# A change to a kernel

A Trainium2 kernel in raw Bass. Each change is traced through the code before it is run; then its result is given, and at the end why.

## The inputs

From the reference program:

~~~python
D_MODEL = 1024
BATCH = 1
SEQ = 256
DEPTH = 1
CHUNK = 64
N_META = 16
Q_BLOCK = 128
EPS = 1e-6
GLA_HEADS = 4
GLA_DK = 64
GLA_DV = 128
GLA_GATE_RANK = 16
GLA_TAU = 16.0
GLA_QK = GLA_HEADS * GLA_DK
GLA_VW = GLA_HEADS * GLA_DV
MLA_HEADS = 4
MLA_Q_RANK = 256
MLA_KV_RANK = 128
MLA_NOPE = 128
MLA_ROPE = 64
MLA_V = 128
MLA_OUT = MLA_HEADS * MLA_V
ROPE_BASE = 10000.0
D_MIX = GLA_VW + MLA_OUT
IN_WIDTHS = (GLA_QK, GLA_QK, GLA_VW, GLA_VW, GLA_GATE_RANK, MLA_Q_RANK, MLA_KV_RANK, MLA_ROPE)
D_IN = sum(IN_WIDTHS)
N_GROUPS = 8
EXPERTS_PER_GROUP = 8
N_EXPERTS = N_GROUPS * EXPERTS_PER_GROUP
TOP_K = 2
D_EXPERT = 512
MOE_BLOCK = 128
DEPTH_2 = 2
N_MEM = 256
N_MIXERS = 2
D_MIX_2 = D_MODEL
XA_HEADS = 4
XA_HEAD_DIM = D_MODEL // 16
D_XA = XA_HEADS * XA_HEAD_DIM
D_TOK = D_MIX_2 - D_XA
CONV_WIDTH = 3
ML_HEADS = 4
ML_HEAD_DIM = D_TOK // ML_HEADS
ML_CHUNK = 64
QK_CONV_WIDTH = 4
D_FF = 256 * int(math.ceil(8 * D_MODEL / 3 / 256))
LN_EPS = 1e-5
def setup_inputs(seed=0):
    out = dict(first_inputs(seed))
    for name, value in second_inputs(seed + 1).items():
        if name != "x":
            out[name + "_2"] = value
    return out
def setup_inputs(seed=0):
    import zlib
    import numpy as np
    out = dict(_drawn_inputs(seed))
    spreads = {}
    factors = {'gla_out_norm': 17.936,
     'mla_q_norm': 5.203,
     'mla_kv_norm': 6.314,
     'router_group_b': 33.719,
     'router_expert_b': 21.985,
     'head_norm_g_2': 29.938,
     'gla_b_a': 3.688,
     'ffn_norm': 7.242}
    for name, (base, spread) in spreads.items():
        noise = np.random.default_rng([zlib.crc32(name.encode()), seed]).standard_normal(out[name].shape)
        drawn = base * np.exp(spread * noise) if base else spread * noise
        out[name] = __import__('jax').numpy.asarray(drawn.astype(out[name].dtype))
    for name, factor in factors.items():
        out[name] = (out[name] * factor).astype(out[name].dtype)
    return out
~~~

## The kernel

This version passes the check below. Parts that the changes do not touch are left out, as marked.

~~~python
import numpy as np
from contextlib import ExitStack
import concourse.bass as bass
from concourse import mybir
F32 = mybir.dt.float32
I32 = mybir.dt.int32
ALU = mybir.AluOpType
ACT = mybir.ActivationFunctionType
AX = mybir.AxisListType
P = 128
D = 1024
KD = D // P
S = 256
TT = S // P
META = 16
L = S + META
# ... lines 17 to 22 left out
RANK, TAU = 16, 16.0
# ... lines 24 to 28 left out
NG, EG, NE, DE = 8, 8, 64, 512
SLOT = 32
FAR = 65536.0
QUAD = P // SLOT
# ... lines 33 to 36 left out
OVER_QUADS = -(-OVER_BLOCKS // QUAD)
OVER_AT = QUADS // 2
SLOTS = 8
XCHUNKS = 3 * NE
XH, XD = 4, 64
NM = 256
# ... lines 43 to 45 left out
FC = 256
NFC = FF // FC
# ... lines 48 to 67 left out
def rep(ap, n):
    return ap.unsqueeze(1).broadcast_to([ap.shape[0], n, ap.shape[1]])
# ... lines 70 to 74 left out
def counts(*names):
    return {name: n + 1 for n, name in enumerate(names)}
SCALE = float(NOPE + ROPE) ** -0.5
N_PARAMS = 22
WARM = 12
# ... lines 80 to 93 stand in the diff
        sem = K.sem
        self.ld = {n: sem("f_ld_" + n) for n in ("x0", "x1", "meta", "small", "params", "a", "lat", "k", "q", "v", "r", "out", "mem", "kv")}
        self.made, self.shown, self.masked = sem("f_made"), sem("f_shown"), sem("f_masked")
        self.turned, self.proj, self.gla, self.mla, self.mem, self.route = (
            sem("f_" + n) for n in ("turned", "proj", "gla", "mla", "mem", "route"))
        self.a_norm, self.a_proj, self.a_gla, self.a_mla, self.a_mem, self.a_route = (
            sem("f_a_" + n) for n in ("norm", "proj", "gla", "mla", "mem", "route"))
        self.v_u, self.v_ut, self.v_gla, self.v_mla, self.v_route = (sem("f_v_" + n) for n in ("u", "ut", "gla", "mla", "route"))
    def sync(self, sp):
        K, M, Y, ld, dram = self.K, self.M, self.Y, self.ld, self.dram
        w_in = dram["w_in"][0].rearrange("(k p) n -> p k n", p=P)
        wqb = dram["mla_w_qb"][0].rearrange("(k p) (h n) -> k p h n", p=P, h=MH)
        def params(dst, src):
            sp.dma_start(dst, src).then_inc(ld["params"], 16)
        for t in range(TT):
            sp.dma_start(K.h[:, t, :], dram["x"][0, t * P:(t + 1) * P, :]).then_inc(ld[f"x{t}"], 16)
        sp.dma_start(M.Wa[:, :, 0:ROPE], w_in[:, :, C_KR:C_KR + ROPE]).then_inc(ld["a"], 16)
        sp.dma_start(M.Wa[:, :, ROPE:ROPE + RANK], w_in[:, :, C_A:C_A + RANK]).then_inc(ld["a"], 16)
        sp.dma_start(M.Wlat[:, :, :], w_in[:, :, C_QL:C_QL + QR + KVR]).then_inc(ld["lat"], 16)
        sp.dma_start(M.Wk[:, :, :], w_in[:, :, C_K:C_K + GH * DK]).then_inc(ld["k"], 16)
        sp.dma_start(M.Wq[:, :, :], w_in[:, :, C_Q:C_Q + GH * DK]).then_inc(ld["q"], 16)
        sp.dma_start(M.Wv[:, :, :], w_in[:, :, C_V:C_V + GH * DV]).then_inc(ld["v"], 16)
# ... lines 116 to 126 left out
        sp.dma_start(M.Wr[:, :, :], w_in[:, :, C_R:C_R + GH * DV]).then_inc(ld["r"], 16)
        params(M.wr[:, :, 0:NG], dram["router_group_w"][0].rearrange("(p k) n -> p k n", k=KD))
        params(M.wr[:, :, NG:NG + NE], dram["router_expert_w"][0].rearrange("(p k) n -> p k n", k=KD))
        params(M.br[:, 0:NG], dram["router_group_b"][0].partition_broadcast(P))
        params(M.br[:, NG:NG + NE], dram["router_expert_b"][0].partition_broadcast(P))
        params(M.fng[:, :], dram["ffn_norm"][0].rearrange("(p k) -> p k", k=KD))
        sp.wait_ge(self.turned, 4)
        sp.dma_start(Y.mem[:, :, :], dram["mem_2"][0].rearrange("(t p) d -> p t d", p=P)).then_inc(ld["mem"], 16)
        sp.dma_start(K.wout[:, :, :], dram["w_out"][0].rearrange("(k p) n -> p k n", p=P)).then_inc(ld["out"], 16)
        sp.wait_ge(self.proj, PROJ["r"])
# ... lines 137 to 143 stand in the diff
                sp.wait_ge(self.mla, MLA["o"])
# ... lines 145 to 154 stand in the diff
        uS = M.uT
        us = M.uT[:, :, META:L]
        def group(o, lhs, rhs):
            for k in range(KD):
                i = pe.matmul(o, lhs(k), rhs(k), start=(k == 0), stop=(k == KD - 1))
            return i
# ... lines 161 to 175 left out
        pe.wait_ge(ld["a"], 32)
        pe.wait_ge(self.v_ut, 5)
        group(ps[0:ROPE + RANK, 5, 0:L], lambda k: M.Wa[:, k, :], lambda k: uS[:, k, :]).then_inc(self.proj, 1)
        pe.wait_ge(ld["lat"], 16)
        group(ps[:, 6, 0:L], lambda k: M.Wlat[:, k, QR:QR + KVR], lambda k: uS[:, k, :]).then_inc(self.proj, 1)
# ... lines 181 to 183 left out
        pe.wait_ge(ld["small"], 80)
# ... lines 185 to 188 left out
        pe.wait_ge(ld["k"], 16)
        group(ps[:, 2, 0:L], lambda k: M.Wk[:, k, 0:P], lambda k: uS[:, k, :]).then_inc(self.proj, 1)
        pe.wait_ge(self.made, 2)
        pe.wait_ge(self.a_proj, A_PROJ["sqkv"])
        pe.matmul(ps[:, 4, 0:L], M.inv128[:, :], M.sqkv[:, :], start=True, stop=True).then_inc(self.proj, 1)
# ... lines 194 to 209 left out
        for hh in range(MH):
# ... lines 211 to 224 left out
        for hh in range(MH):
# ... lines 226 to 251 left out
        pe.wait_ge(ld["mem"], 16)
        for t in range(TT):
# ... lines 254 to 256 left out
            i.then_inc(self.mem, 1)
        pe.wait_ge(ld["r"], 16)
# ... lines 259 to 264 left out
        for n, (b, lo) in enumerate(((3, 0), (3, S), (0, 0), (0, S))):
            for hh in range(GH):
                pair, par = divmod(hh, 2)
# ... lines 268 to 285 left out
        pe.wait_ge(self.made, 4)
        scores(0, lambda hh: (6 + hh // 2, (hh % 2) * S), META + P)
        pe.wait_ge(self.a_gla, A_GLA["att"])
# ... lines 289 to 299 stand in the diff
        for t in range(TT):
            for hh in range(GH):
                pair, par = divmod(hh, 2)
# ... lines 303 to 324 left out
        for hh in range(MH):
# ... lines 326 to 331 left out
        pe.wait_ge(ld["out"], 16)
        pe.wait_ge(self.v_gla, V_GLA["y"])
        for t in range(TT):
            for n in range(2):
                for k in range(4):
# ... lines 337 to 359 stand in the diff
        pe.matmul(ps[:, 5, 0:NE], K.earlier[:, :], M.hot[:, 0, :], start=True, stop=True)
        pe.matmul(ps[:, 5, NE:2 * NE], K.earlier[:, :], M.hot[:, 1, :], start=True, stop=False)
        pe.matmul(ps[:, 5, NE:2 * NE], K.ones[:, :], M.hot[:, 0, :], start=False, stop=True)
        pe.matmul(ps[:, 5, 2 * NE:3 * NE], K.ones[:, :], M.hot[:, 0, :], start=True, stop=False)
        pe.matmul(ps[:, 5, 2 * NE:3 * NE], K.ones[:, :], M.hot[:, 1, :], start=False, stop=True).then_inc(self.route, 1)
        values(1)
# ... lines 366 to 375 stand in the diff
                    i = pe.matmul(ps[:, 7, x * 256:(x + 1) * 256], Y.memT[:, k, x * P:(x + 1) * P], Y.wv1[:, k, :],
                                  start=(k == 0), stop=(k == KD - 1))
        i.then_inc(self.mem, 1)
    def blocks(self, pe):
        K, M, ps = self.K, self.M, self.ps
        pe.wait_ge(self.v_route, V_ROUTE["cmp"])
        pe.matmul(ps[0:1, 7, 0:OVER_QUADS * QUAD], K.ones[0:NE, 0:1], M.cmp[:, :], start=True, stop=True).then_inc(self.route, 1)
    def scalar(self, a):
        K, M, Y, ps, ld, dram = self.K, self.M, self.Y, self.ps, self.ld, self.dram
        def copy(dst, src, sem, **kw):
            a.activation(dst, src, ACT.Copy, **kw).then_inc(sem, 1)
        two = lambda b, n: ps[:, b:b + 2, 0:n]
        a.dma_start(M.hM[:, :], dram["meta_tokens"]).then_inc(ld["meta"], 16)
        a.dma_start(M.mixg[:, :], dram["mix_norm"][0].rearrange("(k p) -> p k", p=P), allow_slow_non_contiguous=True).then_inc(ld["meta"], 16)
# ... lines 390 to 393 left out
        for t in range(TT):
            a.wait_ge(ld[f"x{t}"], 16)
            K.ac(a, a.activation(M.junk[:, :], K.h[:, t, :], ACT.Square, scale=D ** -0.5, accum_out=M.ss[:, t:t + 1]))
            root(M.rs[:, t:t + 1], M.ss[:, t:t + 1], P).then_inc(self.a_norm, 1)
        a.wait_ge(ld["meta"], 32)
# ... lines 399 to 404 left out
        for dst, src in small:
            a.dma_start(dst, src, allow_slow_non_contiguous=True).then_inc(ld["small"], 16)
# ... lines 407 to 409 left out
        a.wait_ge(self.proj, PROJ["kv"])
        a.activation(M.sqkv[:, :], ps[:, 6, 0:L], ACT.Square).then_inc(self.a_proj, 1)
        a.wait_ge(self.proj, PROJ["ql"])
        a.activation(M.sqql[:, :, :], ps[:, 7, :].rearrange("p (m t) -> p m t", m=2), ACT.Square).then_inc(self.a_proj, 1)
# ... lines 414 to 454 left out
        for t in range(TT):
            a.wait_ge(self.mem, t + 1)
# ... lines 457 to 462 left out
        for qt in range(TT):
            for hh in range(MH):
# ... lines 465 to 467 left out
                src = ps[:, 6 + hh // 2, (hh % 2) * S:(hh % 2) * S + META + P] if qt == 0 else ps[:, (1, 2, 4, 5)[hh], 0:L]
# ... lines 469 to 484 left out
        for n in range(2):
            a.activation(M.rinv[:, 2 * n:2 * n + 2, :], M.rinv[:, 2 * n:2 * n + 2, :], ACT.Exp, scale=-0.5).then_inc(self.a_gla, 1)
        a.wait_ge(self.mla, MLA["o"])
        copy(M.yT[:, 4:8, :], ps[:, 1:3, :].rearrange("p b (h t) -> p (b h) t", h=2), self.a_mla)
        for t in range(TT):
# ... lines 490 to 510 stand in the diff
    def vector(self, v):
        K, M, ps, ld = self.K, self.M, self.ps, self.ld
# ... lines 513 to 520 left out
        for t in range(TT):
            v.wait_ge(self.a_norm, t + 1)
            c(v.reciprocal(M.rs[:, t:t + 1], M.rs[:, t:t + 1]))
            v.tensor_scalar(K.u[:, t, :], K.h[:, t, :], M.rs[:, t:t + 1], None, ALU.mult).then_inc(self.v_u, 1)
# ... lines 525 to 543 left out
        v.wait_ge(ld["params"], 16 * N_PARAMS)
# ... lines 545 to 570 left out
        for par in range(2):
# ... lines 572 to 581 left out
        for par in range(2):
# ... lines 583 to 587 left out
        for n in range(NCH):
            v.wait_ge(self.gla, GLA["u1"] if n < 2 else GLA["u3"])
# ... lines 590 to 619 left out
        for n in range(2):
            v.wait_ge(self.a_gla, A_GLA["rinv"] + n)
            v.wait_ge(self.v_gla, V_GLA["or0"] + n)
# ... lines 623 to 646 stand in the diff
        def first_hot(out, val, top):
            c(v.tensor_tensor(M.tmp8[:, :, :], val, G8(top, EG), ALU.is_ge))
            c(v.tensor_tensor(M.tmp8[:, :, :], M.tmp8[:, :, :], M.i8[:, :, :], ALU.mult))
            c(v.tensor_reduce(M.t1[:, :], M.tmp8[:, :, :], AX.X, ALU.min))
            c(v.tensor_tensor(out, M.i8[:, :, :], G8(M.t1[:, :], EG), ALU.is_equal))
        first_hot(M.gh[:, :, :], gl, M.t0[:, :])
# ... lines 653 to 658 left out
        c(v.scalar_tensor_tensor(out=M.sel[:, :, :], in0=M.h1[:, :, :], scalar=-BIG, in1=M.sel[:, :, :], op0=ALU.mult, op1=ALU.add))
        c(v.tensor_reduce(M.m2[:, :], M.sel[:, :, :], AX.X, ALU.max))
        v.tensor_tensor(M.ee[:, :], M.m2[:, :], M.m1[:, :], ALU.subtract).then_inc(self.v_route, 1)
        first_hot(M.h2[:, :, :], M.sel[:, :, :], M.m2[:, :])
        for t in range(TT):
            for dst, one in ((M.x1, M.h1), (M.x2, M.h2)):
# ... lines 665 to 671 stand in the diff
        c(v.reciprocal(K.gate[:, 0, :], M.t0[:, :]))
        c(v.tensor_tensor(K.gate[:, 1, :], K.gate[:, 0, :], M.ee[:, :], ALU.mult))
        v.wait_ge(self.route, ROUTE["rank"])
        rank = ps[:, 5, 0:2 * NE].rearrange("p (t e) -> p t e", t=TT)
        v.tensor_tensor(M.pos[:, :, :], rank, rep(M.e32[:, :], TT), ALU.add)
        v.tensor_scalar(M.hot[:, :, :], rank, float(SLOT), FAR, ALU.is_ge, ALU.mult)
# ... lines 678 to 683 left out
        K, M = self.K, self.M
# ... lines 685 to 692 left out
    def bounds(self, v):
        K, M, ps = self.K, self.M, self.ps
# ... lines 695 to 707 left out
        v.tensor_scalar(M.cmp[:, :], K.iota[0:NE, 0:OVER_QUADS * QUAD], M.ecol[:, 0:1], None, ALU.is_ge).then_inc(self.v_route, 1)
    def table(self, v):
        K, M, ps = self.K, self.M, self.ps
# ... lines 711 to 713 left out
        K, M = self.K, self.M
# ... lines 715 to 731 left out
        K.pc(g, g.affine_select(out=K.earlier[:, :], in_=K.ones[:, :], compare_op=ALU.is_gt, fill=0.0, base=0, pattern=[[1, P]],
                                channel_multiplier=-1))
# ... lines 734 to 763 left out
class Experts:
    def __init__(self, K, E, N, X, front):
        sem = K.sem
        self.front = front
        self.K, self.E, self.N, self.X, self.nc, self.ps = K, E, N, X, K.nc, K.ps
# ... lines 769 to 784 left out
    def sync(self, sp):
        K, E = self.K, self.E
        src = [K.dram["expert_w_" + kind][0].rearrange("e (p k) n -> e p (k n)", p=P) for kind in ("gate", "up", "down")]
# ... lines 788 to 810 left out
    def tensor(self, pe):
        K, E, N, ps = self.K, self.E, self.N, self.ps
# ... lines 813 to 849 left out
        def turn_hid():
            for f in range(4):
                i = pe.transpose(ps[:, 0, f * P:(f + 1) * P], E.hid[:, f::4], K.ident[:, :])
            return i
        def combine(x, t):
            for c in range(2):
# ... lines 856 to 861 stand in the diff
            gather().then_inc(self.x_mm, 1)
            if q:
                pe.wait_ge(self.mix_out, q)
# ... lines 865 to 872 left out
        for q in range(QUADS):
            at = 3 * QUAD * q
            if q == 0:
                pe.wait_ge(self.mix_out, 1)
            wait_four(at)
# ... lines 878 to 884 stand in the diff
            if q == 4:
                pe.wait_ge(self.ld_ln, 80)
                pe.wait_ge(self.front.v_route, V_ROUTE["table"])
                pe.transpose(ps[:, 7, 0:104], N.lnr[:, :], K.ident[0:104, 0:104])
                pe.transpose(ps[:, 7, 104:170], N.cqr[:, :], K.ident[0:66, 0:66]).then_inc(self.ln_mm, 1)
# ... lines 890 to 903 left out
                    combine_half(q % 2, m)
                return
            if q == 4:
# ... lines 907 to 913 stand in the diff
                pe.wait_ge(self.x_out, 2 * q + 4)
            combine(q % 2, 1).then_inc(self.c_mm, 1)
# ... lines 916 to 936 left out
    def scalar(self, a):
        K, E, N, ps, dram = self.K, self.E, self.N, self.ps, self.K.dram
# ... lines 939 to 944 left out
        for q in range(QUADS):
            at = 3 * QUAD * q
            a.wait_ge(self.spent, at + QUAD)
# ... lines 948 to 954 stand in the diff
                a.dma_start(N.lnr[8:56, :], dram["ln_g_2"].rearrange("l i (k p) -> (l i k) p", p=P)).then_inc(self.ld_ln, 16)
                a.dma_start(N.lnr[56:104, :], dram["ln_b_2"].rearrange("l i (k p) -> (l i k) p", p=P)).then_inc(self.ld_ln, 16)
# ... lines 957 to 959 left out
            if q == 4:
                a.wait_ge(self.ln_mm, 1)
                a.activation(N.lnT[:, :], ps[:, 7, 0:170], ACT.Copy).then_inc(self.ln_out, 1)
            a.wait_ge(self.h_mm, q + 1)
            a.activation(E.hT[:, :, :], ps[:, 0, :].rearrange("p (f n) -> p f n", f=4), ACT.Copy).then_inc(self.h_out, 1)
# ... lines 965 to 969 left out
            a.activation(E.y[:, :], ps[:, 2:4, :].rearrange("p b n -> p (b n)"), ACT.Copy).then_inc(self.y_out, 1)
            if q == OVER_AT - 1:
                x = q % 2
                used = self.over(a)
                with a.Fori(0, OVER_QUADS) as o:
                    with a.If(used > o * QUAD):
# ... lines 976 to 980 left out
                        a.activation(E.hT[:, :, :], ps[:, 0, :].rearrange("p (f n) -> p f n", f=4), ACT.Copy).then_inc(self.o_h_out, 1)
                        a.wait_ge(self.o_done, o + 1)
                        a.wait_ge(self.o_mix_out, o + 1)
                        a.activation(E.y[:, :], ps[:, 2:4, :].rearrange("p b n -> p (b n)"), ACT.Copy).then_inc(self.o_y, 1)
    def last_tail(self, a):
        K, E, N, ps = self.K, self.E, self.N, self.ps
        for m in range(2):
            cols = slice(m * 512, (m + 1) * 512)
            a.wait_ge(self.spent, XCHUNKS - 2 + 2 * m)
            a.activation(E.y[:, cols], ps[:, 2 + m, :], ACT.Copy).then_inc(self.y_out, 1)
# ... lines 991 to 999 left out
        K, E, N, ps = self.K, self.E, self.N, self.ps
# ... lines 1001 to 1086 left out
AT_FFN = [0, FPOS + 14, 2 * FPOS + 14, 3 * FPOS + 31]
# ... lines 1088 to 1094 left out
DB = {1: 0, 2: 1, 6: 2, 5: 3, 3: 4, 7: 5, 4: 6}
# ... lines 1096 to 1102 left out
def whole(K, M, E, N, X, Y, out):
    nc, ps, sem, dram, h = K.nc, K.ps, K.sem, K.dram, K.h
# ... lines 1105 to 1108 left out
    xs = {n: sem("x_" + n) for n in ("qx", "xs_mm", "xmax", "xp", "xt_mm", "xt_out", "xo_mm", "xo_out", "xy_mm", "xy_out")}
    cs = {n: sem("c_" + n) for n in ("gate", "pad", "b")}
    ls = {n: sem("l_" + n) for n in ("gates", "na", "lf", "em_in", "em", "row", "pad", "conv", "silu", "va", "og", "bc_mm", "col_mm",
                                     "col", "wt", "masked", "sc_mm", "pt", "num_mm", "hv", "hroot", "ogg", "y", "y_mm", "y_out")}
    front = Front(K, M, E, Y)
# ... lines 1114 to 1123 left out
    OUT_K = [3, 0, 1, 2]
    E, QE = CW - 1, QW - 1
    SC = XD ** -0.5
# ... lines 1127 to 1137 left out
    with nc.Block() as block:
# ... lines 1139 to 1176 left out
        def _(pe):
# ... lines 1178 to 1190 left out
            def ffn(n, j):
                at, t0, t1 = AT_FFN[n], slice(0, P), slice(P, S)
                def product(c, p):
                    bank, lo = GU[p]
                    bank += 4 if c % 2 == 0 else 0
                    for which in range(2):
                        i = at + 2 * c + which
                        w, m = w8(i), N.sums[:, sum_slot(n, 2 * c + which), :, :].rearrange("p j (k f) -> p j k f", k=4)
                        for k in range(4):
# ... lines 1200 to 1203 left out
                            mm = pe.matmul(ps[:, bank, lo + which * P:lo + (which + 1) * P], a, b, start=(k == 0), stop=(k == 3))
# ... lines 1205 to 1221 left out
                def down(c, p):
# ... lines 1223 to 1227 left out
                    mm = pe.matmul(ps[:, DB[p], :], a, b, start=(c == 0), stop=(c == NFC - 1))
# ... lines 1229 to 1270 left out
            def group(i, bank):
                wait_chunk(pe, i)
                for f2 in range(2):
                    for k in range(KD):
                        mm = pe.matmul(ps[:, bank, f2 * S:(f2 + 1) * S], w8(i)[:, k, f2 * P:(f2 + 1) * P], N.xT[:, k, :],
                                       start=(k == 0), stop=(k == KD - 1))
                mm.then_inc(s["spent"], 1)
            def tile_group(i, bank, t):
                if t == 0:
                    wait_chunk(pe, i)
                for f2 in range(2):
                    for k in range(KD):
                        mm = pe.matmul(ps[:, bank, f2 * S + t * P:f2 * S + (t + 1) * P], w8(i)[:, k, f2 * P:(f2 + 1) * P],
                                       N.xT[:, k, t * P:(t + 1) * P], start=(k == 0), stop=(k == KD - 1))
                return mm
            def scores(layer):
# ... lines 1287 to 1294 stand in the diff
                for n in range(TT * XH):
                    for m in range(2):
                        i = pe.transpose(ps[:, 4 + n // 2, ((n % 2) * 2 + m) * P:((n % 2) * 2 + m + 1) * P],
                                         X.xp[:, n, m * P:(m + 1) * P], K.ident[:, :])
                i.then_inc(xs["xt_mm"], 1)
            def attend(layer):
                pe.wait_ge(xs["xt_out"], layer + 1)
                for n in range(TT * XH):
                    t, hh = divmod(n, XH)
                    for m in range(2):
                        mm = pe.matmul(ps[:, 4, n * XD:(n + 1) * XD], X.xpT[:, n, m, :], K.memv[:, layer, m, hh * XD:(hh + 1) * XD],
                                       start=(m == 0), stop=(m == 1))
                mm.then_inc(xs["xo_mm"], 1)
            def turn_o(layer):
                pe.wait_ge(xs["xo_out"], layer + 1)
# ... lines 1310 to 1312 left out
                i.then_inc(xs["xy_mm"], 1)
            def out_part(at, n, t, m):
                for k2 in range(2):
                    mm = pe.matmul(yb(t, m), X.mixT[:, 2 * OUT_K[n] + k2, t * P:(t + 1) * P], w2(at + n)[:, k2, m * 512:(m + 1) * 512],
                                   start=(n == 0 and k2 == 0), stop=(n == 3 and k2 == 1))
                if t == 1 and m == 1:
                    mm.then_inc(s["spent"], 1)
                elif n == 3:
                    mm.then_inc(s["bank"], 1)
            def out_memory(at, layer):
                wait_chunk(pe, at)
                pe.wait_ge(xs["xy_out"], layer + 1)
# ... lines 1325 to 1366 left out
            def lstm():
# ... lines 1368 to 1394 left out
                for hh in range(HH):
                    mm = pe.matmul(ps[:, 6 + hh // 2, (hh % 2) * S:(hh % 2 + 1) * S], X.rowsel[:, hh, :], X.Mr[:, :],
# ... lines 1397 to 1403 left out
                def token_group(i, bank):
                    wait_chunk(pe, i)
                    for t in range(TT):
                        for k in range(KD):
                            mm = pe.matmul(ps[:, bank, t * FC:(t + 1) * FC], N.xT[:, k, t * P:(t + 1) * P], w8(i)[:, k, :],
# ... lines 1409 to 1418 left out
                PART = [(0, 1, 0), (2, 1, 64), (3, 4, 0), (5, 4, 64)]
# ... lines 1420 to 1422 left out
                for st in range(TT):
                    for hh in range(HH):
                        o = ps[:, 4 + hh // 2, (hh % 2) * S:(hh % 2 + 1) * S] if st == 0 else ps[:, 6, hh * P:(hh + 1) * P]
                        A, B, lo = PART[hh]
# ... lines 1427 to 1429 left out
                        mm = pe.matmul(o, kb[:, st * P:(st + 1) * P], qb[:, st * P:S], start=False, stop=True)
# ... lines 1431 to 1434 left out
                for t in range(TT):
                    for hh in range(HH):
                        o = ps[:, 4 + 2 * t + hh // 2, (hh % 2) * 256:(hh % 2) * 256 + HD + 1]
                        for st in range(t + 1):
                            mm = pe.matmul(o, X.wt[:, st, hh, t * P:(t + 1) * P], X.va[:, st, hh, :], start=(st == 0), stop=(st == t))
# ... lines 1440 to 1467 left out
        def _(a):
# ... lines 1469 to 1480 left out
            def spread(j, t):
                a.wait_ge(s["turned"], 4 * j + 2 * t + 2)
                for k in range(4):
                    src = ps[:, 2 * t + 1, k * P:(k + 1) * P]
# ... lines 1485 to 1518 left out
            def exps(layer):
                a.wait_ge(xs["xmax"], layer + 1)
                for n in range(TT * XH):
                    a.activation(X.xp[:, n, :], ps[:, 4 + n // 2, (n % 2) * NM:(n % 2 + 1) * NM], ACT.Exp, bias=X.xmx[:, n:n + 1],
                                 scale=SC, accum_out=X.xsum[:, n:n + 1]).then_inc(xs["xp"], 1)
# ... lines 1524 to 1579 left out
        def _(v):
# ... lines 1581 to 1597 left out
            def spread(j, t):
                v.wait_ge(s["turned"], 4 * j + 2 * t + 1)
                for k in range(4):
                    src = ps[:, 2 * t, k * P:(k + 1) * P]
# ... lines 1602 to 1779 left out
                    weight_sums(2, 0)
                    weight_sums(2, 1)
                merged(n, j + 1, 0.5 / ALPHA, at + FPOS)
# ... lines 1783 to 1790 stand in the diff
                v.tensor_scalar(X.xmx[:, :], X.xmx[:, :], -SC, None, ALU.mult).then_inc(xs["xmax"], 1)
            def attended(layer):
                v.wait_ge(xs["xp"], TT * XH * (layer + 1))
                c(v.reciprocal(X.xsum[:, :], X.xsum[:, :]))
                v.wait_ge(xs["xo_mm"], layer + 1)
                v.tensor_tensor(X.xo[:, :, :].rearrange("p t (h e) -> p (t h) e", h=XH),
                                ps[:, 4, :].rearrange("p (n e) -> p n e", e=XD), mid(X.xsum[:, :], XD), ALU.mult).then_inc(xs["xo_out"], 1)
            def turned_out(layer):
                v.wait_ge(xs["xy_mm"], layer + 1)
                v.tensor_copy(X.mixT[:, 6:8, :], ps[:, 5, :].rearrange("p (m t) -> p m t", m=2)).then_inc(xs["xy_out"], 1)
# ... lines 1801 to 1960 left out
def place(nc, into, prefix, at, end, **shapes):
    for name, (shape, dt) in shapes.items():
        into.tiles[name] = nc.alloc_sbuf_tensor_at(prefix + name, list(shape), dt, offset=at)
        at += -(-int(np.prod(shape[1:])) * 4 // 32) * 32
        assert at <= end, (name, at - end)
    return at
def f(*shape):
    return (shape, F32)
def network(nc, dram, out):
    K = Kit()
    K.nc, K.dram = nc, dram
    with ExitStack() as ctx:
        K.sem = lambda name: ctx.enter_context(nc.semaphore(name))
        K.vc, K.ac, K.pc = Chain(K.sem("v_chain")), Chain(K.sem("a_chain")), Chain(K.sem("p_chain"))
        K.ps = ctx.enter_context(nc.psum_tensor("banks", [P, 8, 512], F32))
        base = -(-nc.sbuf_base // 32) * 32
        size = (nc.sbuf_usable_end - base) // 128 * 128
        ctx.enter_context(nc.sbuf_tensor("arena", [P, size // 4], F32))
# ... lines 1979 to 1985 stand in the diff
        at = place(nc, K, "k_", at, end, gate=f(P, 2, TT), slot=f(P, 2, TT), slotq=f(P, QUADS, 2 * TT),
                   table=((1, OVER_QUADS * QUAD + 1), I32))
        work = place(nc, E, "e_", at, end, fng=f(P, KD))
        A = end - SLOTS * 16384
        T = [A + n * 16384 for n in range(SLOTS)]
        place(nc, E, "e_", A, end, W=f(P, SLOTS, 4 * D))
        place(nc, X, "x_", A, T[4], ring=f(P, RING, KD * FC))
        low = place(nc, K, "k_", work, A, u=f(P, TT, D))
        E.arrived = [K.sem(f"e_arrived{n}") for n in range(SLOTS)]
        M.fng = E.fng
        place(nc, M, "p_", T[0], T[1], Wk=f(P, KD, GH * DK), Wq=f(P, KD, GH * DK))
        place(nc, M, "p_", T[1], T[2], Wa=f(P, KD, ROPE + RANK), Wlat=f(P, KD, QR + KVR))
        place(nc, M, "p_", T[2], T[3], Wv=f(P, KD, GH * DV))
        place(nc, M, "p_", T[3], T[4], Wr=f(P, KD, GH * DV))
        place(nc, K, "k_", T[4], T[6], wout=f(P, KD, D))
        place(nc, M, "p_", T[6], end, hM=f(META, D), uM=f(META, D), uT=f(P, KD, L), qT=f(P, 2, S), kT=f(P, 2, L), gx=f(P, 2, L), ge=f(P, 2, L),
              gl=f(P, 2, L), gb=f(P, 2, L), keep=f(P, 2, L))
        place(nc, M, "q_", T[0], T[1], kn=f(P, MH, L), qn=f(P, MH, S), vv=f(P, TT, MH * MV))
# ... lines 2004 to 2027 stand in the diff
        place(nc, M, "q_", k0, w4, junk2=f(P, D))
        place(nc, M, "p_", w5, A, rtq=f(P, 2, S), rtc=f(P, 2, S))
        place(nc, M, "q_", w2, w3, qr=f(ROPE + 1, MH, S))
        n0 = place(nc, E, "e_", low, A, one=f(P, 4, TT, P), pick=f(P, TT, P), mix=f(P, TT, P), mixT=f(P, 2, TT, P))
        n1 = place(nc, E, "e_", n0, A, act=f(P, DE), hid=f(P, DE), xT=f(P, 2, KD, P), hT=f(P, 4, P))
        place(nc, E, "e_", n0, n1, y=f(P, D))
        late = w5 - 12288
# ... lines 2035 to 2048 stand in the diff
        place(nc, X, "x_", n1, A - 4096, act=f(P, 2, 4, P), cb=f(P, 2, 4, 2, P), us=f(P, 3, 2, P), xs=f(P, 4, 4, P), p1=f(P, 2, 2, P))
        place(nc, X, "x_", xe, A - 4096, hs=f(P, 4, 4, P))
        place(nc, X, "x_", n1 + 4096, A - 4096, ud=f(P, 3, 512), pd=f(P, 512))
        place(nc, X, "x_", T[4], end, sums=f(P, SUMS, 4, 512), hT=f(P, NFC, 4, P))
        place(nc, X, "x_", T[4], end, xp=f(P, TT * XH, NM), xpT=f(P, TT * XH, 2, P), pad=f(P, 12, S + QW - 1), cv=f(P, 12, S),
              qkh=f(64, 4, S), rowsel=f(HH, HH, P), wt=f(P, TT, HH, S), va=f(P, TT, HH, HD + 1))
        N.xT, N.b, N.act, N.hT, N.cb, N.us, N.xs, N.ud, N.sums, N.hs, N.p1, N.pd = X.xT, X.b, X.act, X.hT, X.cb, X.us, X.xs, X.ud, X.sums, X.hs, X.p1, X.pd
        X.hh = X.pad[:, :, :].rearrange("p i t -> p (i t)")[:, 0:TT * TOK].rearrange("p (t n) -> p t n", t=TT)
        X.cg = X.wt[:, :, :, :].rearrange("p a b t -> p (a b) t")[:, 0:6, :]
        N.junk = E.one[:, :, :, :].rearrange("p n t k -> p (n t k)")
# ... lines 2059 to 2070 left out
def kernel(**inputs):
# ... lines 2072 to 2076 left out
    dram = {name: nc.dram_tensor("in_" + name, a.shape, mybir.dt.from_np(a.dtype), kind="ExternalInput").ap()
# ... lines 2078 to 2082 left out
~~~

## The check

Each version is built for the chip and then run in the instruction-level simulator with its race detector on. The run must end, and the outputs must be finite and agree with the reference within bounds. A version can fail by a data race, a semaphore race, a deadlock, NaN or inf, wrong values, a read of memory that it has not written, or a refusal by the build. The simulator fills memory that was never written with NaN and refuses most reads of bytes that still belong to an earlier tile.

## Change 1, to the kernel above

~~~diff
--- before.py
+++ after.py
@@ -80,14 +80,14 @@
 PROJ = counts("a", "kv", "ql", "gate", "k0", "okv", "oql", "k1", "q", "v0", "v1", "vm", "r0", "r")
 GLA = counts("ket", "att0", "att", "u0", "u1", "u2", "u3", "o", "on0", "on1")
 MLA = counts("kn0", "kn1", "rope", "qn", "vv", "vvm", "s0", "s1", "s2", "s3", "pt0", "pt1", "o")
-ROUTE = counts("h0", "h1", "t0", "t1", "logits", "rank", "be")
+ROUTE = counts("h0", "t0", "h1", "t1", "logits", "rank", "be")
 A_PROJ = counts("al", "kr", "sqkv", "sqql", "k0", "k1", "q", "v0", "v1", "vm")
 A_GLA = counts("ln", "eb", "enb", "dec", "ket0", "ket1", "kem", "att0", "att", "r0", "r", "sq0", "sq", "rinv", "rinv1")
 A_MLA = counts("rk", "rq", "kn0", "kn1", "qn", "vv", "vvm", "p0", "p1", "p2", "p3", "p4", "p5", "p6", "p7", "pta0", "pt0", "pta1", "ptb",
                "pt", "y")
 V_GLA = counts("x", "na", "b", "ke", "st0", "st1", "st2", "st3", "or0", "or1", "y0", "y")
 V_MLA = counts("ql", "qr", "m0", "m1", "m2", "m3", "p0", "p1")
-V_ROUTE = counts("h0", "h1", "u0", "u1", "ut0", "ut1", "gexp", "dexp", "hot", "cmp", "table")
+V_ROUTE = counts("h0", "h1", "ut0", "ut1", "rs", "gexp", "dexp", "hot", "cmp", "table")
 class Front:
     def __init__(self, K, M, E, Y):
         self.K, self.M, self.E, self.Y, self.nc, self.ps, self.dram = K, M, E, Y, K.nc, K.ps, K.dram
@@ -137,7 +137,8 @@
         sp.wait_ge(self.v_gla, V_GLA["ke"])
         sp.wait_ge(self.a_gla, A_GLA["dec"])
         wkv = [dram["w_kv_mem_2"][l].rearrange("(k p) n -> p k n", p=P) for l in range(2)]
-        sp.dma_start(Y.wkv0[:, :, :], wkv[0]).then_inc(ld["kv"], 16)
+        sp.dma_start(Y.wkv0[:, :, :], wkv[0][:, :, P:512]).then_inc(ld["kv"], 16)
+        sp.dma_start(Y.wk00[:, :, :], wkv[0][:, :, 0:P]).then_inc(ld["kv"], 16)
         sp.dma_start(Y.wk10[:, :, :], wkv[1][:, :, 0:P]).then_inc(ld["kv"], 16)
         for c in (0, 1, 2, 3, 4, 5, 7, 6):
             if c == 0:
@@ -145,10 +146,11 @@
             if c == 3:
                 sp.wait_ge(self.route, ROUTE["h1"])
             if c == 6:
+                sp.wait_ge(self.a_route, 4)
                 sp.wait_ge(self.v_route, V_ROUTE["gexp"])
                 sp.dma_start(Y.wk11[:, :, :], wkv[1][:, :, P:256]).then_inc(ld["kv"], 16)
                 sp.dma_start(Y.wv1[:, :, :], wkv[1][:, :, 256:512]).then_inc(ld["kv"], 16)
-                sp.wait_ge(self.mem, 6)
+                sp.wait_ge(self.mem, 5)
             sp.dma_start(self.E.W[:, c, :], expert_chunk(K, c)).then_inc(self.E.arrived[c], 16)
     def tensor(self, pe):
         K, M, Y, ps, ld = self.K, self.M, self.Y, self.ps, self.ld
@@ -289,11 +291,9 @@
         pe.wait_ge(self.a_gla, A_GLA["r"])
         scores(1, lambda hh: ((1, 2, 4, 5)[hh], 0), L)
         def keys(x):
-            if x == 0:
-                pe.wait_ge(ld["kv"], 32)
-            group(ps[:, 0, x * NM:(x + 1) * NM], lambda k: Y.wkv0[:, k, x * P:(x + 1) * P], lambda k: Y.memT[:, k, :]).then_inc(self.mem, 1)
+            group(ps[:, 0, x * NM:(x + 1) * NM], lambda k: Y.wkv0[:, k, 0:P], lambda k: Y.memT[:, k, :]).then_inc(self.mem, 1)
         def values(x):
-            group(ps[:, 1, x * 256:(x + 1) * 256], lambda k: Y.memT[:, k, x * P:(x + 1) * P], lambda k: Y.wkv0[:, k, 256:512])\
+            group(ps[:, 1, x * 256:(x + 1) * 256], lambda k: Y.memT[:, k, x * P:(x + 1) * P], lambda k: Y.wkv0[:, k, P:384])\
                 .then_inc(self.mem, 1)
         pe.wait_ge(self.masked, 2)
         pe.wait_ge(self.v_gla, V_GLA["st3"])
@@ -337,23 +337,28 @@
                     pe.matmul(ps[:, 4 + 2 * t + n, :], M.yT[:, k, t * P:(t + 1) * P], K.wout[:, k, n * 512:(n + 1) * 512],
                               start=(k == 0), stop=False)
         pe.wait_ge(self.a_mla, A_MLA["y"])
+        def turn_rows(t):
+            pe.wait_ge(self.v_route, V_ROUTE["h0"] + t)
+            for k in range(KD):
+                i = pe.transpose(ps[:, 4 + 2 * t + k // 4, (k % 4) * P:(k % 4 + 1) * P], K.h[:, t, k::KD], K.ident[:, :])
+            i.then_inc(self.route, 1)
         for t in range(TT):
             for n in range(2):
                 for k in range(4, KD):
                     i = pe.matmul(ps[:, 4 + 2 * t + n, :], M.yT[:, k, t * P:(t + 1) * P], K.wout[:, k, n * 512:(n + 1) * 512],
                                   start=False, stop=(k == KD - 1))
+                if (t, n) == (1, 0):
+                    turn_rows(0)
             i.then_inc(self.route, 1)
-        keys(0)
-        for t in range(TT):
-            pe.wait_ge(self.v_route, V_ROUTE["u0"] + t)
-            for k in range(KD):
-                i = pe.transpose(ps[:, 4 + 2 * t + k // 4, (k % 4) * P:(k % 4 + 1) * P], K.u[:, t, k * P:(k + 1) * P], K.ident[:, :])
-            i.then_inc(self.route, 1)
-        for t in range(TT):
+        def logits(t):
             pe.wait_ge(self.v_route, V_ROUTE["ut0"] + t)
             for k in range(KD):
                 i = pe.matmul(ps[:, 4 + 2 * t, 0:NG + NE], M.rT[:, k, t * P:(t + 1) * P], M.wr[:, k, :], start=(k == 0), stop=(k == KD - 1))
-        i.then_inc(self.route, 1)
+            return i
+        pe.wait_ge(ld["kv"], 48)
+        logits(0)
+        turn_rows(1)
+        logits(1).then_inc(self.route, 1)
         keys(1)
         values(0)
         pe.wait_ge(self.v_route, V_ROUTE["hot"])
@@ -366,10 +371,13 @@
     def late_memory(self, pe, q):
         Y, ps = self.Y, self.ps
         if q == 1:
-            pe.wait_ge(self.ld["kv"], 64)
+            pe.wait_ge(self.ld["kv"], 80)
             for x, w in enumerate((Y.wk10, Y.wk11)):
                 for k in range(KD):
                     i = pe.matmul(ps[:, 7, x * NM:(x + 1) * NM], w[:, k, :], Y.memT[:, k, :], start=(k == 0), stop=(k == KD - 1))
+        elif q == 3:
+            for k in range(KD):
+                i = pe.matmul(ps[:, 7, 0:NM], Y.wk00[:, k, :], Y.memT[:, k, :], start=(k == 0), stop=(k == KD - 1))
         else:
             for x in range(2):
                 for k in range(KD):
@@ -490,21 +498,28 @@
             a.wait_ge(self.v_route, V_ROUTE["h0"] + t)
             K.ac(a, a.activation(M.junk2[:, :], K.h[:, t, :], ACT.Square, scale=D ** -0.5, accum_out=M.ss[:, t:t + 1]))
             root(M.rs[:, t:t + 1], M.ss[:, t:t + 1], P).then_inc(self.a_route, 1)
-        a.wait_ge(self.mem, 4)
+        a.wait_ge(self.v_route, V_ROUTE["rs"])
+        for t in range(TT):
+            a.activation(K.u[:, t, :].rearrange("p (k n) -> p k n", k=KD), K.h[:, t, :].rearrange("p (n k) -> p k n", k=KD), ACT.Copy,
+                         scale=M.rs[:, t:t + 1]).then_inc(self.a_route, 1)
+        a.wait_ge(self.mem, 3)
         for par in range(2):
-            a.activation(K.memk[:, 0, par::2, :], ps[64 * par:64 * (par + 1), 0, :].rearrange("p (m t) -> p m t", m=2), ACT.Copy)
+            a.activation(K.memk[0:64, 2 + par, :], ps[64 * par:64 * (par + 1), 0, NM:2 * NM], ACT.Copy)
         a.wait_ge(self.v_route, V_ROUTE["gexp"])
         a.activation(M.ge8[:, :, :], M.ge8[:, :, :], ACT.Exp).then_inc(self.a_route, 1)
         a.wait_ge(self.v_route, V_ROUTE["dexp"])
         a.activation(M.ee[:, :], M.ee[:, :], ACT.Exp).then_inc(self.a_route, 1)
-        a.wait_ge(self.mem, 6)
+        a.wait_ge(self.mem, 5)
         a.activation(K.memv[:, 0, :, :], ps[:, 1, :].rearrange("p (t n) -> p t n", t=TT), ACT.Copy)
     def late_memory_out(self, a, q):
         K, ps = self.K, self.ps
-        a.wait_ge(self.mem, 6 + q)
-        if q == 1:
+        a.wait_ge(self.mem, 5 + q)
+        if q == 3:
             for par in range(2):
-                i = a.activation(K.memk[:, 1, par::2, :], ps[64 * par:64 * (par + 1), 7, :].rearrange("p (m t) -> p m t", m=2), ACT.Copy)
+                i = a.activation(K.memk[0:64, par, :], ps[64 * par:64 * (par + 1), 7, 0:NM], ACT.Copy)
+        elif q == 1:
+            for par in range(2):
+                i = a.activation(K.memk[64:128, par::2, :], ps[64 * par:64 * (par + 1), 7, :].rearrange("p (m t) -> p m t", m=2), ACT.Copy)
         else:
             i = a.activation(K.memv[:, 1, :, :], ps[:, 7, :].rearrange("p (t n) -> p t n", t=TT), ACT.Copy)
         i.then_inc(self.a_mem, 1)
@@ -623,24 +638,25 @@
             v.tensor_tensor(M.yT[:, 2 * n:2 * n + 2, :], M.yT[:, 2 * n:2 * n + 2, :], M.rinv[:, 2 * n:2 * n + 2, :],
                             ALU.mult).then_inc(self.v_gla, 1)
         for t in range(TT):
-            v.wait_ge(self.route, ROUTE["h0"] + t)
+            v.wait_ge(self.route, ROUTE["h0"] + 2 * t)
             v.tensor_tensor(K.h[:, t, :], K.h[:, t, :], ps[:, 4 + 2 * t:6 + 2 * t, :].rearrange("p b n -> p (b n)"),
                             ALU.add).then_inc(self.v_route, 1)
         for t in range(TT):
-            v.wait_ge(self.a_route, t + 1)
-            c(v.reciprocal(M.rs[:, t:t + 1], M.rs[:, t:t + 1]))
-            v.tensor_scalar(K.u[:, t, :].rearrange("p (k n) -> p k n", k=KD), K.h[:, t, :].rearrange("p (n k) -> p k n", k=KD),
-                            M.rs[:, t:t + 1], None, ALU.mult).then_inc(self.v_route, 1)
-        for t in range(TT):
-            v.wait_ge(self.route, ROUTE["t0"] + t)
+            v.wait_ge(self.route, ROUTE["t0"] + 2 * t)
             for b in range(2):
                 i = v.tensor_tensor(M.rT[:, 4 * b:4 * b + 4, t * P:(t + 1) * P],
                                     ps[:, 4 + 2 * t + b, :].rearrange("p (k n) -> p k n", k=4),
                                     mid(M.fng[:, 4 * b:4 * b + 4], P), ALU.mult)
             i.then_inc(self.v_route, 1)
+        v.wait_ge(self.a_route, 2)
+        v.reciprocal(M.rs[:, :], M.rs[:, :]).then_inc(self.v_route, 1)
+        v.wait_ge(self.v_route, V_ROUTE["rs"])
         v.wait_ge(self.masked, 4)
         v.wait_ge(self.route, ROUTE["logits"])
-        c(v.tensor_tensor(M.lg[:, :, :], ps[:, 4:7:2, 0:NG + NE], rep(M.br[:, :], TT), ALU.add))
+        for t in range(TT):
+            i = v.scalar_tensor_tensor(out=M.lg[:, t, :], in0=ps[:, 4 + 2 * t, 0:NG + NE], scalar=M.rs[:, t:t + 1], in1=M.br[:, :],
+                                       op0=ALU.mult, op1=ALU.add)
+        c(i)
         gl = M.lg[:, :, 0:NG]
         c(v.tensor_reduce(M.t0[:, :], gl, AX.X, ALU.max))
         v.tensor_tensor(M.ge8[:, :, :], gl, G8(M.t0[:, :], NG), ALU.subtract).then_inc(self.v_route, 1)
@@ -665,7 +681,7 @@
                 i = v.tensor_tensor(dst[:, t, :].rearrange("p (g e) -> p g e", g=NG), mid(M.gh[:, t, :], EG), rep(one[:, t, :], NG), ALU.mult)
         c(i)
         v.tensor_tensor(M.hot[:, :, :], M.x1[:, :, :], M.x2[:, :, :], ALU.add).then_inc(self.v_route, 1)
-        v.wait_ge(self.a_route, 4)
+        v.wait_ge(self.a_route, 6)
         c(v.tensor_reduce(M.gp[:, :], M.ge8[:, :, :], AX.X, ALU.add))
         c(v.tensor_scalar(M.t0[:, :], M.ee[:, :], 1.0, None, ALU.add))
         c(v.tensor_tensor(M.t0[:, :], M.t0[:, :], M.gp[:, :], ALU.mult))
@@ -856,6 +872,8 @@
                 i = pe.matmul(ps[:, 6 - 2 * t + c, :], E.mixT[:, x, t, :], E.y[:, c * 512:(c + 1) * 512], start=True, stop=True)
             return i
         def pick(q):
+            if q == 0:
+                pe.wait_ge(self.front.a_route, 4)
             pe.wait_ge(self.select, q + 1)
             if q >= 2:
                 pe.wait_ge(self.summed, TT * (q - 1))
@@ -878,7 +896,7 @@
             into(0, at % SLOTS, q % 2, 2 * q + 1).then_inc(self.spent, QUAD)
             if q < QUADS - 1:
                 pick(q + 1)
-            if q in (1, 2):
+            if q in (1, 2, 3):
                 self.front.late_memory(pe, q)
             if q == 0:
                 self.front.blocks(pe)
@@ -907,7 +925,7 @@
                 pe.wait_ge(self.ln_out, 1)
             pe.wait_ge(self.y_out, q + 1)
             pe.wait_ge(self.mix_out, min(q + 2, QUADS))
-            if q in (1, 2):
+            if q in (1, 2, 3):
                 pe.wait_ge(self.front.a_mem, 4 + q)
             combine(q % 2, 0).then_inc(self.c_mm, 1)
             if q < QUADS - 1:
@@ -948,7 +966,7 @@
             a.activation(E.act[:, :], ps[:, 0, :], ACT.Silu).then_inc(self.gate_out, 1)
             if q < QUADS - 1:
                 mix_out(q + 1)
-            if q in (1, 2):
+            if q in (1, 2, 3):
                 self.front.late_memory_out(a, q)
             if q == 3:
                 a.dma_start(N.lnr[0:8, :], dram["final_norm"].rearrange("(k p) -> k p", p=P)).then_inc(self.ld_ln, 16)
@@ -1287,8 +1305,8 @@
                 pe.wait_ge(xs["qx"], 2 * (layer + 1))
                 for n in range(TT * XH):
                     t, hh = divmod(n, XH)
-                    mm = pe.matmul(ps[:, 4 + n // 2, (n % 2) * NM:(n % 2 + 1) * NM], X.qx[:, hh, t * P:(t + 1) * P],
-                                   K.memk[:, layer, hh, :], start=True, stop=True)
+                    mm = pe.matmul(ps[:, 4 + n // 2, (n % 2) * NM:(n % 2 + 1) * NM], X.qx[64 * layer:64 * (layer + 1), hh, t * P:(t + 1) * P],
+                                   K.memk[64 * layer:64 * (layer + 1), hh, :], start=True, stop=True)
                 mm.then_inc(xs["xs_mm"], 1)
             def turn_p(layer):
                 pe.wait_ge(xs["xp"], TT * XH * (layer + 1))
@@ -1783,8 +1801,8 @@
             def queries(layer, bank, at):
                 v.wait_ge(s["spent"], at + 1)
                 src = ps[:, bank, :].rearrange("p (j t) -> p j t", j=2)
-                v.tensor_copy(X.qx[:, 0::2, :], src[0:64, :, :]).then_inc(xs["qx"], 1)
-                v.tensor_copy(X.qx[:, 1::2, :], src[64:128, :, :]).then_inc(xs["qx"], 1)
+                for par in range(2):
+                    v.tensor_copy(X.qx[64 * layer:64 * (layer + 1), par::2, :], src[64 * par:64 * (par + 1), :, :]).then_inc(xs["qx"], 1)
             def highest(layer):
                 v.wait_ge(xs["xs_mm"], layer + 1)
                 c(v.tensor_reduce(X.xmx[:, :], ps[:, 4:8, :].rearrange("p b (n m) -> p (b n) m", n=2), AX.X, ALU.max))
@@ -1979,7 +1997,7 @@
         end = base + size
         c0 = place(nc, K, "c_", base, end, ident=f(P, P), ones=f(P, P), earlier=f(P, P), iota=f(P, P), iota_i=((P, P), I32), eps=f(P, 4),
                    iotaq=f(P, QUADS), h=f(P, TT, D), ones4=f(HH, S))
-        c1 = place(nc, K, "c_", c0, end, memk=f(64, 2, XH, NM))
+        c1 = place(nc, K, "c_", c0, end, memk=f(P, XH, NM))
         at = place(nc, K, "c_", c1, end, memv=f(P, 2, TT, XH * XD))
         N, E, M, X, Y = Kit(), Kit(), Kit(), Kit(), Kit()
         at = place(nc, N, "n_", at, end, lnT=f(P, 170), stats=f(P, TT, 2, 6), mv=f(P, TT, 2), root=f(P, TT), ss=f(P, 2, TT), warm=f(P, 1))
@@ -2004,24 +2022,25 @@
         place(nc, M, "q_", T[1], T[2], sc=f(P, TT * MH, L), ke_t=f(P, TT, 2, S), kem_t=f(P, S), vvM=f(META, MH * MV))
         place(nc, M, "q_", T[2], T[3], pTa=f(P, MH, S), pTb=f(P, MH, P), pTm=f(META, MH, S), att=f(P, TT, GH, P))
         place(nc, M, "q_", T[3], T[4], sq=f(P, GH, S), rinv=f(P, GH, S), yT=f(P, KD, S))
-        place(nc, Y, "y_", T[6], T[7], wkv0=f(P, KD, 512))
+        place(nc, Y, "y_", T[6], T[7], wkv0=f(P, KD, 384))
         place(nc, Y, "y_", work, low, mem=f(P, TT, D))
         place(nc, M, "q_", work, low, st=f(P, NCH, 2, DV))
-        place(nc, M, "p_", c0, c1, junk=f(P, D), sqql=f(P, 2, S), alT=f(RANK, L))
+        place(nc, M, "p_", c0, c1, junk=f(P, D))
         place(nc, M, "p_", c1, c1 + 4096, sqkv=f(P, L), krS=f(ROPE, L), rt=f(ROPE, L))
         w0 = place(nc, M, "w_", low, A, v=f(P, TT, GH * DV), qz=f(P, 2, 2, S))
         w1 = place(nc, M, "w_", w0, A, wqn=f(P, 2, MH, NOPE))
         w2 = place(nc, M, "w_", w1, A, vM=f(P, GH * DV), kem=f(P, 2, 4, 2 * META))
         w3 = place(nc, M, "w_", w2, A, wqr=f(P, 2, MH, ROPE), wqs=f(P, 2, MH, ROPE), wkvb=f(P, 1024), cos=f(P, L), sin=f(P, L), qlT=f(P, 2, S),
                    kvT=f(P, L))
-        w4 = place(nc, M, "w_", w3, A, wr=f(P, KD, NG + NE), br=f(P, NG + NE))
-        k0 = max(w4, low + 31 * 1024 + 512)
+        k0 = low + 35 * 1024 + 512
+        place(nc, M, "w_", k0 - 2624, k0, wr=f(P, KD, NG + NE), br=f(P, NG + NE))
+        place(nc, M, "p_", w3, k0 - 2624, sqql=f(P, 2, S), alT=f(RANK, L))
         w4 = place(nc, M, "w_", k0, A, ke=f(P, 2, L), krz=f(ROPE + 1, 2, L))
         w5 = place(nc, M, "w_", w4, A, wa2=f(RANK, GH * DK), inv128=f(P, P), inv256=f(P, P),
                    mixg=f(P, KD), ba=f(P, 2), gg=f(P, GH), qg=f(P, 2), kvg=f(P, 1), ss=f(P, TT), rs=f(P, TT), ssM=f(META, 1), rsM=f(META, 1),
                    dec=f(P, 2, NCH + 1), mx=f(P, TT * MH), rsum=f(P, TT * MH), warm=f(P, 1))
         place(nc, Y, "y_", w5, A, memT=f(P, KD, NM))
-        place(nc, Y, "y_", w5 - 16384, w5, wk10=f(P, KD, P), wk11=f(P, KD, P), wv1=f(P, KD, 256))
+        place(nc, Y, "y_", w5 - 20480, w5, wk00=f(P, KD, P), wk10=f(P, KD, P), wk11=f(P, KD, P), wv1=f(P, KD, 256))
         place(nc, M, "q_", low, w0, rT=f(P, KD, S))
         place(nc, M, "q_", w0, w1, rg=f(P, GH, S))
         place(nc, M, "p_", k0, w4, rk=f(P, L), rq=f(P, S))
@@ -2035,14 +2054,14 @@
         place(nc, M, "r_", n0, n0 + 2048, lg=f(P, TT, NG + NE), t0=f(P, TT), t1=f(P, TT), ge8=f(P, TT, NG), tmp8=f(P, TT, EG), gh=f(P, TT, NG),
               gp=f(P, TT), sel=f(P, TT, EG), m1=f(P, TT), m2=f(P, TT), h1=f(P, TT, EG), h2=f(P, TT, EG), ee=f(P, TT))
         place(nc, M, "r_", n0 + 2048, n0 + 4096, cnt=f(P, NE), nb=f(P, NE), ends=f(P, NE), first=f(P, 2, TT))
-        place(nc, M, "r_", n0 + 8192, late - 4096, e64=f(P, TT, NE), x1=f(P, TT, NE), x2=f(P, TT, NE), hot=f(P, TT, NE),
+        place(nc, M, "r_", n0 + 8192, late - 8192, e64=f(P, TT, NE), x1=f(P, TT, NE), x2=f(P, TT, NE), hot=f(P, TT, NE),
               gtm=f(P, NE, RANKS - 1), i8=f(P, TT, EG), i8i=((P, TT, EG), I32), i32=f(P, RANKS), i32i=((P, RANKS), I32), e32i=((P, NE), I32),
               ecol=f(NE, 1), cmp=f(NE, OVER_QUADS * QUAD), pos=f(P, TT, NE), e32=f(P, NE), off=f(P, NE))
         place(nc, N, "n_", w5 - 12288, w5, lnr=f(104, P), cqr=f(66, P))
         place(nc, N, "n_", A - 4096, A, g=f(P, D))
         n1 = place(nc, X, "x_", low, A, b=f(P, D))
         place(nc, X, "x_", work, low, xT=f(P, KD, S))
-        xe = place(nc, X, "x_", n1, A - 4096, mixT=f(P, KD, S), qx=f(XD, XH, S), xo=f(P, TT, XH * XD),
+        xe = place(nc, X, "x_", n1, A - 4096, mixT=f(P, KD, S), qx=f(P, XH, S), xo=f(P, TT, XH * XD),
               og=f(P, TT, TOK), room=f(P, 10, P), xmx=f(P, TT * XH), xsum=f(P, TT * XH), wgate=f(P, KD, 2 * HH), bg=f(32 + HH, 1), hg=f(P, TOK))
         place(nc, X, "x_", xe, A - 4096, fx=f(HH, S), fe=f(HH, S),
               ar=f(HH, S), Mr=f(HH, S), em=f(HH, S), col=f(P, 16), den=f(P, TT * HH, 1), hst=f(P, 8, 6), hmv=f(P, 8, 2), hrs=f(P, 8))
~~~

### Trace

1. Hunks in order.
 - ROUTE becomes h0=1, t0=2, h1=3, t1=4, logits=5, rank=6, be=7. V_ROUTE becomes h0=1, h1=2, ut0=3, ut1=4, rs=5, gexp=6, dexp=7, hot=8, cmp=9, table=10.
 - SP: `wkv0` holds columns 128..511 and a new `wk00` holds 0..127. SP adds a wait on `a_route` 4, and waits for `mem` 5.
 - PE: `keys`/`values` are re-indexed. `turn_rows` transposes K.h, and row 0's call sits inside the out-projection. `logits` is split.
 - Late memory gains q==3 on bank 7. ACT writes K.u, and the `memk` copies change.
 - Vector: rT comes from raw h, and `rs` scales the logits.
 - Experts: `pick(0)` waits on `a_route` 4.
 - Layer 1's `qx` and `memk` move to partitions 64..127.
 - Placement: memk is halved; sqql, alT, wr and br move; wk00 is added.

2. Route order. PE gives route 1 after t=0's banks 4,5, runs (1,0) into bank 6, calls `turn_rows(0)` (waits v_route 1, gives route 2), then (1,1), giving route 3. Vector waits `ROUTE["h0"] + 2 * t`, that is 1 and 3, and `ROUTE["t0"] + 2 * t`, that is 2 and 4. Could PE wait for a vector add that itself needs PE? The h0 add needs only route 1, already given. The h1 add needs 3, which follows. `logits(0)` needs v_route 3, reached with route 2 after h1's add; `turn_rows(1)` needs 2; `logits(1)` needs 4. There is no cycle.

3. Banks. `turn_rows(0)` overwrites banks 4,5 after the h0 add has read them (v_route 1). The group open then is in banks 6 and 7, so no `first_mm` clears its bits. `logits(0)` writes bank 4 after ut0's reads; `turn_rows(1)` writes 6,7 after h1's; `logits(1)` writes 6 after ut1's. The last inc, route 5, orders vector's reads of 4 and 6, since the Trainium skill states that matmuls complete in program order.

4. Values. `K.h[:, t, k::KD]` puts feature 8p+k on partition p, matching `"(p k) n"` of wr and `"(p k) -> p k"` of fng. Normalisation is a per-token factor, and tokens are lg's partitions: `in0` times `M.rs` plus `M.br` is the old result. One tensor input is PSUM and one SBUF, all at partition 0, so the operands are legal.

5. `rs`. ACT's roots give a_route 1, 2. Vector waits 2, and `v.reciprocal(M.rs[:, :], ...)` gives v_route 5, which both vector and ACT wait for before reading. ACT's u gives a_route 3, 4; the exps give 5, 6. Vector's later wait was changed to 6, which covers both exps. A [P,1] scale on an ACTIVATE is a normal operand.

6. Who reads K.u now? `pick(0)` waits a_route 4. ACT's write overlays `st` and `mem`. Their PE readers precede route 4, and vector's own earlier work precedes v_route 5, which ACT awaits.

7. Memory counts. memT transposes give mem 1,2; keys(1) 3; values 4, 5; late q=1,2,3 give 6, 7, 8. ACT waits 3, 5, 5+q and SP waits 5. The kv semaphore: wkv0, wk00, wk10 make 48; wk11 and wv1 make 80. wk11 is issued only after gexp, hence after PE passed 48, so other DMAs cannot fill that count. At q==1 the wait of 80 covers everything, wk00 included.

8. Column check: keys(1) uses stored 0:128 (original 128..255, heads 2,3) into bank 0 columns 256..511, read as `NM:2 * NM` to memk heads 2+par. values use stored 128..383 = 256..511. q==3 gives heads 0,1. q==1 writes layer 1 heads par, par+2 at 64..127. All eight slots get written.

9. Bank 7 at q=3. `pick(4)` waits summed 6, that is combines 0..2 drained, before `late_memory`. PE then waits a_mem 7 before combine overwrites banks 6,7. ACT needs mem 8, which PE gives without waiting on that copy. The q==4 lnr transpose into bank 7 follows. No cycle.

10. Placement bytes, relative to low: w0=8192, w1=12288, w2=15360. In w2..w3: wkvb 19456..23552, cos, sin, qlT 25728..27776, kvT ..28864=w3. sqql is 28864..30912 and alT ..32000. wr/br are 33728..36320, k0=36352, w4=40704, w5=43200 (2496 in between). memk's loss of 4096 offsets k0's 4096, so absolute w5 and memT's end are unchanged and the total still fits. `junk` fills c0..c1's 4096 exactly; sqkv, krS and rt need 3264.

11. wk00 is 22720..26816, the old relative place of wk10, loaded at the same point. wk10 is now 26816..30912, loaded early, over qlT's tail, kvT and sqql. `wkvb`'s last 832 bytes, which hold the last value columns, lay under old wk10; vv and vvm read those columns together with kvT. Their printed PE bodies are left out, so this leans on the same PE instructions preceding `PROJ["r"]`. qlT's first part lay under old wk10 in the same way. sqql is consumed by the oql matmul, counted before r in `PROJ`.

12. wk11 (30912..35008) and wv1 (35008..43200) cover wr, br, junk2 and rs. SP waits gexp (after lg read br and rs, and after route logits) and a_route 4 (after u read rs). That closes the hazard the new scale read would have opened.

13. memT and wk00 are now read until q=3. r_ tiles end by `late - 8192` = 22720, exactly where wk00 starts; n1=22528 is below it. lnr at w5-12288 overlays wk11 only, which was finished at q=1. N.g at A-4096 may overlap memT; its load is in left-out lines and cannot be judged.

14. Layer 1 scores: lhsT and rhs both start at partition 64, a legal row tile with K=64. `queries` writes that half of qx and gives the count of 2 per layer that scores await. The partition shift from PSUM 64*par is one start per operand.

15. The c==3 wait is now route 3, still the last yT/wout read. The removed `wait_ge(ld["kv"], 32)` is replaced by 48 on the same queue, ahead of `keys(1)`.

16. Forecast: no fault stands in the printed lines. The riskiest access is wv1's DMA over `M.rs`, closed by `sp.wait_ge(self.a_route, 4)` with the gexp wait. The residual doubt is the hidden load of N.g and the left-out kvT readers. A pass is expected.

Verdict before the run: it passes the check (chance of passing: 79 in 100).

### Result

The version passed the check. It also gave the right result on a Trainium2 chip.

## Why change 1 passed

A near version failed with a semaphore race:

~~~text
SemaphoreRace: SP (I-296) increments semaphore 190:f_ld_kv from 48 to 64 and is not ordered after PE (I-1543)'s wait for it >= 48, which can be met by SP (I-283) (incremented it to 16), SP (I-284) (incremented it to 32), SP (I-285) (incremented it to 48) and also by SP (I-284) (incremented it to 32), SP (I-285) (incremented it to 48) and this update: on hardware the wait may pass after either.
~~~

From that version to this one:

~~~diff
--- before.py
+++ after.py
@@ -147,4 +147,5 @@
                 sp.wait_ge(self.route, ROUTE["h1"])
             if c == 6:
+                sp.wait_ge(self.a_route, 4)
                 sp.wait_ge(self.v_route, V_ROUTE["gexp"])
                 sp.dma_start(Y.wk11[:, :, :], wkv[1][:, :, P:256]).then_inc(ld["kv"], 16)
@@ -291,5 +292,4 @@
         scores(1, lambda hh: ((1, 2, 4, 5)[hh], 0), L)
         def keys(x):
-            pe.wait_ge(ld["kv"], 48)
             group(ps[:, 0, x * NM:(x + 1) * NM], lambda k: Y.wkv0[:, k, 0:P], lambda k: Y.memT[:, k, :]).then_inc(self.mem, 1)
         def values(x):
@@ -356,4 +356,5 @@
                 i = pe.matmul(ps[:, 4 + 2 * t, 0:NG + NE], M.rT[:, k, t * P:(t + 1) * P], M.wr[:, k, :], start=(k == 0), stop=(k == KD - 1))
             return i
+        pe.wait_ge(ld["kv"], 48)
         logits(0)
         turn_rows(1)
~~~

The easiest place to break was `ld["kv"]`, one count shared by five DMAs: `wkv0`, `wk00` and `wk10` make 48, then `wk11` and `wv1` make 80.

SP issues `wk11` after `sp.wait_ge(self.v_route, V_ROUTE["gexp"])`. Vector gives gexp only after `v.wait_ge(self.route, ROUTE["logits"])`, and PE gives that count with `logits(1).then_inc(self.route, 1)`. Here `pe.wait_ge(ld["kv"], 48)` stands before `logits(0)`. PE has therefore passed 48 before `wk11` can add anything.

In the near version the same wait stood inside `keys`, whose first call, `keys(1)`, follows the logits increment. Nothing then held SP back until PE had passed the wait. The message shows it: I-296 takes `f_ld_kv` from 48 to 64, is not ordered after PE's wait for 48, and that wait could be met by I-284, I-285 and this update, without I-283. I-296 is likely the `wk11` load, and I-283 to I-285 the first three.

The rule comes from the message: a wait must not be reachable through different increments. The Trainium skill's DMA page gives the chip's reason: each DMA adds up to 16 separate increments, so a later DMA's early ones can fill the count before an earlier DMA has landed. `keys(1)` could then read part of `wkv0` stale (not run).

The trace in hindsight. The forecast was right. Step 7 decided it: "wk11 is issued only after gexp, hence after PE passed 48". It gave the conclusion without quoting that the wait precedes `logits(0)`, the placement on which everything turns.

One detail of step 3 is off: `turn_rows(0)` is called after the `k` loop of (1,0), whose last matmul has `stop=(k == KD - 1)`, so bank 6's group is already complete and only bank 7's is open. The conclusion stands, since the transposes write banks 4 and 5.

Step 16 named `wv1` over `M.rs` as riskiest. Recounted, `rs` starts at 42944 from low, inside `wv1`'s 35008 to 43200, so `sp.wait_ge(self.a_route, 4)` does close a real overlap. The message, however, concerned the `kv` count.

Step 11 rested on left-out readers of `wkvb`, `kvT` and `qlT`, and step 13 on an unprinted load of `N.g`. The pass settles both for the checker. The separate right result on the chip is one outcome and does not prove those orders.

To carry over. When several DMAs share one semaphore and a wait takes a count below the final one, check that the wait stands, on its queue, before the increment that lets the next DMA on that semaphore be issued, or that the next DMA is ordered after the increments which the wait counts.
